# A change to a kernel

A Trainium2 kernel in Tile. Each change is traced through the code before it is run; then its result is given, and at the end why.

## The inputs

From the reference program:

~~~python
D_MODEL = 1024
BATCH = 1
SEQ = 128
DEPTH = 1
DEC_BATCH = 1
DEC_SEQ = 512
PAST_LEN = 128
GRID_W = 64
N_HEADS = 8
HEAD_DIM = 64
D_NA = N_HEADS * HEAD_DIM
D_POOL = 512
POOL_WINDOWS = (2, 4, 8, 16)
N_POOL_GROUPS = len(POOL_WINDOWS)
POOL_GROUP = D_POOL // N_POOL_GROUPS
WIN_H = 8
WIN_W = 16
QB_W = 16
KB_W = 2 * QB_W
NQB = GRID_W // QB_W
D_FF = 2816
CONV_W = 3
Q_BLOCK = 128
EPS = 1e-6
NEG_INF = -1e30
D_IN = D_POOL + 3 * D_NA + 2 * D_MODEL
IN_SPLITS = (D_POOL, D_POOL + D_NA, D_POOL + 2 * D_NA, D_POOL + 3 * D_NA, D_POOL + 3 * D_NA + D_MODEL)
kernel_name = "hybrid_pool_natten_dit_step"
_drawn_inputs = setup_inputs
def setup_inputs(seed: int = 0) -> dict:
    key = jax.random.key(seed)
    ks = jax.random.split(key, 24)
    def nrm(k, shape, scale):
        return jax.random.normal(k, shape, jnp.float32) * scale
    return {
        "x_prompt": nrm(ks[0], (BATCH, SEQ, D_MODEL), 1.0),
        "x_sample": nrm(ks[1], (DEC_BATCH, DEC_SEQ, D_MODEL), 1.0),
        "cache_k": nrm(ks[2], (DEC_BATCH, DEPTH, N_HEADS, PAST_LEN, HEAD_DIM), 1.0),
        "cache_v": nrm(ks[3], (DEC_BATCH, DEPTH, N_HEADS, PAST_LEN, HEAD_DIM), 1.0),
        "c": nrm(ks[4], (DEC_BATCH, D_MODEL), 1.0),
        "c_ctx": nrm(ks[5], (D_MODEL,), 1.0),
        "norm_mix_g": 1.0 + nrm(ks[6], (DEPTH, D_MODEL), 0.1),
        "norm_ffn_g": 1.0 + nrm(ks[7], (DEPTH, D_MODEL), 0.1),
        "w_mod": nrm(ks[8], (DEPTH, D_MODEL, 6 * D_MODEL), 0.5 * D_MODEL ** -0.5),
        "b_mod": nrm(ks[9], (DEPTH, 6 * D_MODEL), 0.02),
        "w_in": nrm(ks[10], (DEPTH, D_MODEL, D_IN), D_MODEL ** -0.5),
        "q_norm_g": 1.0 + nrm(ks[11], (DEPTH, HEAD_DIM), 0.1),
        "k_norm_g": 1.0 + nrm(ks[12], (DEPTH, HEAD_DIM), 0.1),
        "pool_w": nrm(ks[13], (DEPTH, N_POOL_GROUPS, POOL_GROUP, POOL_GROUP), POOL_GROUP ** -0.5),
        "pool_scale": 1.0 + nrm(ks[14], (DEPTH, D_POOL), 0.1),
        "na_rpb": nrm(ks[15], (DEPTH, N_HEADS, 2 * WIN_H - 1, 2 * WIN_W - 1), 0.1),
        "w_pool_proj": nrm(ks[16], (DEPTH, D_POOL, D_MODEL), D_POOL ** -0.5),
        "w_na_proj": nrm(ks[17], (DEPTH, D_NA, D_MODEL), D_NA ** -0.5),
        "w_o": nrm(ks[18], (DEPTH, D_MODEL, D_MODEL), D_MODEL ** -0.5),
        "w_up": nrm(ks[19], (DEPTH, D_MODEL, 2 * D_FF), D_MODEL ** -0.5),
        "ffn_conv_w": nrm(ks[20], (DEPTH, CONV_W, 2 * D_FF), CONV_W ** -0.5),
        "ffn_conv_b": nrm(ks[21], (DEPTH, 2 * D_FF), 0.02),
        "w_down": nrm(ks[22], (DEPTH, D_FF, D_MODEL), D_FF ** -0.5),
    }
def setup_inputs(seed=0):
    import zlib
    import numpy as np
    out = dict(_drawn_inputs(seed))
    spreads = {}
    factors = {'cache_k': 6.131,
     'cache_v': 4.911,
     'q_norm_g': 8.0,
     'pool_scale': 3.989,
     'na_rpb': 8.0,
     'ffn_conv_b': 8.0}
    for name, (base, spread) in spreads.items():
        noise = np.random.default_rng([zlib.crc32(name.encode()), seed]).standard_normal(out[name].shape)
        drawn = base * np.exp(spread * noise) if base else spread * noise
        out[name] = jnp.asarray(drawn.astype(out[name].dtype))
    for name, factor in factors.items():
        out[name] = (out[name] * factor).astype(out[name].dtype)
    return out
~~~

## The kernel

This version passes the check below. Parts that the changes do not touch are left out, as marked.

~~~python
from contextlib import ExitStack
import numpy as np
import concourse.bass as bass
import concourse.tile as tile
from concourse import mybir
from concourse.masks import make_identity
from concourse._compat import with_exitstack
F32 = mybir.dt.float32
F32R = mybir.dt.float32r
AF = mybir.ActivationFunctionType
ALU = mybir.AluOpType
AX = mybir.AxisListType
PSUM = bass.MemoryType.PSUM
P = 128
D = 1024
KT = 8
SEQ = 128
LAT = 512
T = SEQ + LAT
GRID_W = 64
ROWS = 8
NH = 8
DH = 64
DFF = 2816
NF = DFF // P
EPS = 1e-6
NEG = -1e30
WIN_W = 16
WINDOWS = (2, 4, 8, 16)
TC = 644
HB = 322
C_CTX, C_LAT = 1, 131
SRAW = 6
NACC = 5
GF = (2, 1)
NSB = 6
MID = 4
CUT = 256
G0 = 10
GRP = 2
V_C, V_CC = 0, 8
V_BSA, V_BCA, V_BSF, V_BCF = 16, 24, 32, 40
V_GM, V_GF = 48, 56
V_CW, V_CB = 64, 64 + 132
V_PS = V_CB + 44
V_QG, V_KG = V_PS + 4, V_PS + 5
V_BGA, V_BGF = V_PS + 6, V_PS + 14
NV = V_PS + 22
KSTART = (0, 64, 192, 256)
def tok_cols(t):
    return slice(t * P, (t + 1) * P)
@with_exitstack
def body(ctx, tc, A):
    nc = tc.nc
    MULT, ADD, SUB, MIN = ALU.mult, ALU.add, ALU.subtract, ALU.min
    def mm3(out, whi, wlo, xhi, xlo, start, stop):
        nc.tensor.matmul(out, lhsT=whi, rhs=xhi, start=start, stop=False)
        nc.tensor.matmul(out, lhsT=whi, rhs=xlo, start=False, stop=False)
        nc.tensor.matmul(out, lhsT=wlo, rhs=xhi, start=False, stop=stop)
    def pool(stack, name, bufs=1, side="left", space=bass.MemoryType.SB):
        return stack.enter_context(tc.tile_pool(name=name, bufs=bufs, space=space, reuse_waits="tile",
                                                side=side if space == bass.MemoryType.SB else None))
    def two(ap):
        return ap.rearrange("p (a b) -> p a b", a=2)
    const = pool(ctx, "const")
    wp = pool(ctx, "wp")
    ident = const.tile([P, P], F32, name="ident")
    make_identity(nc, ident)
    vec = const.tile([P, NV], F32, name="vec")
    nc.sync.dma_start(vec, A["vec"])
    sel = const.tile([P, 2], F32, name="sel")
    nc.gpsimd.dma_start(sel, A["sel"])
    eps = const.tile([P, 1], F32, name="eps")
    nc.gpsimd.memset(eps, EPS)
    bca1 = const.tile([P, 8], F32, name="bca1")
    mraw = const.tile([P, 4, 2, 8], F32, name="mraw")
    dscr = pool(ctx, "dscr", space=bass.MemoryType.DRAM)
    gscr = dscr.tile([2, 16, P], F32, name="gscr")
    xscr = dscr.tile([P, 5, D], F32, name="xscr")
    qg8 = const.tile([P, 1], F32, name="qg8")
    nc.vector.tensor_scalar(out=bca1[:, 0:8], in0=vec[:, V_BCA:V_BCA + 8], scalar1=1.0, scalar2=None, op0=ADD)
    nc.vector.tensor_scalar(out=qg8, in0=vec[:, V_QG:V_QG + 1], scalar1=DH ** -0.5, scalar2=None, op0=MULT)
    mA = const.tile([P, 2, 8, 2], F32, name="mA")
    mS = const.tile([P, 2, 8, 2], F32, name="mS")
    cz = const.tile([P, 8, 32], F32, name="cz")
    warm = const.tile([P, 1], F32, name="warm")
# ... lines 87 to 91 left out
    PS = pool(ctx, "ps", 3, space=PSUM)
    def ps_acc():
        return PS.tile([P, 512], F32, tag="acc", name="acc", bufs=NACC)
    def ps_small():
        return PS.tile([P, 512], F32, tag="sm", name="sm", bufs=8 - NACC)
    def ps_five():
        return [ps_acc() for _ in range(4)] + [ps_small() if NACC < 5 else ps_acc()]
    pinned = [3]
    def load_raw(src, tp=None):
        r = (tp or wp).tile([P, 1024], F32, tag="raw", name="raw", bufs=SRAW if tp else 3)
        dma = nc.sync.dma_start(r, src)
        if tp or pinned[0] > 0:
            tc.keep_in_program_order(dma)
            pinned[0] -= 0 if tp else 1
        return r
    def split_to(raw, hi, lo):
        nc.scalar.copy(hi, raw)
        nc.vector.tensor_tensor(out=lo, in0=raw, in1=hi.bitcast(F32), op=SUB)
    def load_w(src, own=None):
        r = load_raw(src)
        hi, lo = [(own or wp).tile([P, 1024], F32R, tag=n, name=n, bufs=1 if own else 2) for n in ("whi", "wlo")]
        split_to(r, hi, lo)
        return hi, lo
    def mod_rows(chunk, rp):
        ps = ps_small()
        for half in range(2):
            r = load_raw(A["wm"][2 * chunk + half], rp)
            for k4 in range(4):
                nc.tensor.matmul(ps[32 * k4:32 * k4 + 32, :256], lhsT=cz[:, half * 4 + k4, :],
                                 rhs=r[:, k4 * 256:(k4 + 1) * 256], start=(half == 0), stop=(half == 1))
        rows = rp.tile([P, 256], F32, tag="mrows", name="mrows", bufs=2)
        nc.scalar.copy(rows, ps[:, :256])
        return rows
    def mod_scale_shift(kt, rows):
        ps = ps_small()
        nc.tensor.matmul(ps[:, 0:2], lhsT=rows[:, :P], rhs=sel, start=True, stop=True)
        nc.tensor.matmul(ps[:, 2:4], lhsT=rows[:, P:], rhs=sel, start=True, stop=True)
        nc.vector.tensor_scalar(out=mS[:, 0, kt, :], in0=ps[:, 0:2], scalar1=vec[:, V_BSA + kt:V_BSA + kt + 1],
                                scalar2=None, op0=ADD)
        nc.vector.tensor_scalar(out=mA[:, 0, kt, :], in0=ps[:, 2:4], scalar1=bca1[:, kt:kt + 1],
                                scalar2=vec[:, V_GM + kt:V_GM + kt + 1], op0=ADD, op1=MULT)
    def load_cond(tp):
        crow = tp.tile([P, 2, D], F32, name="crow", bufs=1)
        for c in range(2):
            tc.keep_in_program_order(nc.sync.dma_start(crow[:, c, :], A["cond"][c:c + 1, :].to_broadcast([P, D])))
        tc.keep_in_program_order(nc.scalar.activation(crow, crow, AF.Silu))
        return crow
    def mod_part(part, crow, tp, bufs=2):
        for kt in range(KT):
            r = tp.tile([P, D], F32, name="mw", bufs=bufs)
            nc.sync.dma_start(r, A["wmT"][part * KT + kt])
            p = tp.tile([P, D], F32, name="mp", bufs=1)
            nc.gpsimd.tensor_tensor(out=p, in0=r, in1=crow[:, 0, :], op=MULT)
            nc.gpsimd.tensor_tensor(out=r, in0=r, in1=crow[:, 1, :], op=MULT)
            nc.scalar.activation(p, p, AF.Copy, accum_out=mraw[:, part, 0, kt:kt + 1])
            nc.scalar.activation(r, r, AF.Copy, accum_out=mraw[:, part, 1, kt:kt + 1])
            yield
        v = (V_BSF, V_BCF, V_BGA, V_BGF)[part]
        nc.vector.tensor_tensor(out=mraw[:, part], in0=mraw[:, part],
                                in1=vec[:, v:v + 8].unsqueeze(1).to_broadcast([P, 2, 8]), op=ADD)
        if part == 0:
            nc.vector.tensor_copy(mS[:, 1].rearrange("p k c -> p c k"), mraw[:, 0])
        elif part == 1:
            nc.vector.scalar_tensor_tensor(out=mA[:, 1].rearrange("p k c -> p c k"), in0=mraw[:, 1], scalar=1.0,
                                           in1=vec[:, V_GF:V_GF + 8].unsqueeze(1).to_broadcast([P, 2, 8]),
                                           op0=ADD, op1=MULT)
        else:
            ps = ps_small()
            nc.tensor.transpose(ps[:16, :P], mraw[:, part].rearrange("p c k -> p (c k)"), ident)
            g = tp.tile([16, P], F32, name="grow", bufs=1)
            nc.vector.tensor_copy(g, ps[:16, :P])
            nc.sync.dma_start(gscr[part - 2], g)
    def tok_step(ps, kt, hi, lo, wh, wl):
        for t in range(5):
            xh, xl = hi[:, kt, tok_cols(t)], lo[:, kt, tok_cols(t)]
            nc.tensor.matmul(ps[t], lhsT=xh, rhs=wh, start=(kt == 0), stop=False)
            nc.tensor.matmul(ps[t], lhsT=xh, rhs=wl, start=False, stop=False)
            nc.tensor.matmul(ps[t], lhsT=xl, rhs=wh, start=False, stop=(kt == KT - 1))
    def halves(w, kk):
        return tuple(x[:, kk * 512:(kk + 1) * 512] for x in w)
    def mt_steps(outs, whi, wlo, xhi, xlo, nk, ncol, cut=lambda x, k, c, n: x[:, k, c:c + n]):
        wh = whi.rearrange("p (k c) -> p k c", c=P)
        wl = wlo.rearrange("p (k c) -> p k c", c=P)
        for k in range(nk):
            st, sp = k == 0, k == nk - 1
            for w, x, a, b in ((wh, xhi, True, False), (wh, xlo, False, False), (wl, xhi, False, True)):
                for o, (c, n) in zip(outs, ncol):
                    nc.tensor.matmul(o[:, :n], lhsT=w[:, k], rhs=cut(x, k, c, n), start=st and a, stop=sp and b)
            yield
    def run(steps):
        for _ in steps:
            pass
    est = ExitStack()
    hp = pool(est, "hp")
    hhi = hp.tile([P, KT, T], F32R, name="hhi")
    hlo = hp.tile([P, KT, T], F32R, name="hlo")
    en = ExitStack()
    na = pool(en, "nap", 1, "right").tile([P, 4, T], F32, name="na")
    eatt = ExitStack()
    vp = pool(eatt, "vp", 1, "right")
    VV = vp.tile([P, 10, 512], F32, name="vv")
    V, VS, VX, VC = [VV[:, j, :] for j in range(4)], [VV[:, 4 + j, :] for j in range(4)], VV[:, 8, :], VV[:, 9, :]
# ... lines 194 to 198 left out
    xnT = xp.tile([P, 5, KT, P], F32, name="xnT")
# ... lines 200 to 204 left out
    def load_x(t):
        if t == 0:
            nc.sync.dma_start(xts[0], A["xc"])
        else:
            for hb in range(2):
                nc.sync.dma_start(xts[t][hb * 64:hb * 64 + 64, :], xl_blocks[2 * (t - 1) + hb])
    def load_wv():
        wr.append(load_raw(A["wtok"][len(wr)], sp))
    def split_wv():
        hi = sp.tile([P, 1024], F32R, tag="vhi", name="vhi", bufs=4)
        lo = sp.tile([P, 1024], F32R, tag="vlo", name="vlo", bufs=4)
        r = wr[len(wv)]
        tc.keep_in_program_order(nc.scalar.copy(hi, r))
        nc.gpsimd.tensor_tensor(out=lo, in0=r, in1=hi.bitcast(F32), op=SUB)
        wv.append((hi, lo))
    def normalise(t):
        xt = xts[t]
        ssq = xp.tile([P, 1], F32, tag="ssq", name="ssq", bufs=5)
        nc.scalar.activation(junk[:, t * D:(t + 1) * D], xt, AF.Square, accum_out=ssq)
        std = xp.tile([P, 1], F32, tag="std", name="std", bufs=5)
        nc.scalar.activation(std, ssq, AF.Sqrt, bias=eps, scale=1.0 / D)
        rstd = xp.tile([P, 1], F32, tag="rstd", name="rstd", bufs=5)
# ... lines 227 to 238 left out
    def make_h(kt, c0=0, c1=T):
        hf = xp.tile([P, T], F32, tag="hf", name="hf", bufs=2)
        for c, a, b in ((0, max(c0, SEQ), c1), (1, c0, min(c1, SEQ))):
            if a < b:
                nc.vector.tensor_scalar(out=hf[:, a:b].rearrange("p (t c) -> p t c", c=P),
                                        in0=xnT[:, a // P:b // P, kt, :], scalar1=mA[:, 0, kt, c:c + 1],
                                        scalar2=mS[:, 0, kt, c:c + 1], op0=MULT, op1=ADD)
        nc.scalar.copy(hhi[:, kt, c0:c1], hf[:, c0:c1])
        nc.vector.tensor_tensor(out=hlo[:, kt, c0:c1], in0=hf[:, c0:c1], in1=hhi[:, kt, c0:c1].bitcast(F32), op=SUB)
# ... lines 248 to 267 left out
    for kt in range(KT):
# ... lines 269 to 284 left out
    for t in range(5):
        dst = VX if t == 0 else V[t - 1]
        if t % 2:
            nc.vector.tensor_copy(dst, acc[t])
        else:
            nc.scalar.copy(dst, acc[t])
    nc.gpsimd.dma_start(A["new_v"].rearrange("h s d -> s h d"), VX.rearrange("p (h d) -> p h d", h=NH))
    for j, (a, b) in enumerate(((V[0], V[1]), (V[1], VC), (VC, V[2]), (V[2], V[3]))):
        nc.gpsimd.dma_start(VS[j][0:64], a[64:128])
        nc.gpsimd.dma_start(VS[j][64:128], b[0:64])
    e0.close()
    e2 = ExitStack()
    t1 = pool(e2, "t1p").tile([P, KT, T], F32, name="t1")
    qkp = pool(eatt, "qkp", 2, "right")
    e1 = ExitStack()
    zp = pool(e1, "zp", 2)
    kgb = zp.tile([P, DH], F32, name="kgb", bufs=1)
    nc.gpsimd.dma_start(kgb, A["kg"].to_broadcast([P, DH]))
    KCOL = (640, 0, 128, 384, 512)
    mods = mod_part(0, crow, zp)
    roots = []
    def qk_product(half, mid=None):
        acc = ps_five()
        for u in range(4):
            w = ahead.pop(0) if ahead else load_w(A["wtok"][4 + 4 * half + u])
            for kk in range(2):
                tok_step(acc, 2 * u + kk, hhi, hlo, *halves(w, kk))
            if u == 1 and mid:
                mid()
            next(mods, None)
        ss = zp.tile([P, 5, 8], F32, name="ss", bufs=2)
        zs = []
        for t in range(5):
            z = zp.tile([P, 512], F32, name="z", bufs=5)
            if t % 2:
                nc.vector.tensor_copy(z, acc[t])
            else:
                nc.scalar.copy(z, acc[t])
            sq = zp.tile([P, 512], F32, name="sq", bufs=1)
            nc.vector.tensor_tensor(out=sq, in0=z, in1=z, op=MULT)
            nc.vector.tensor_reduce(out=ss[:, t, :], in_=sq.rearrange("p (h d) -> p h d", h=8), op=ADD, axis=AX.X)
            zs.append(z)
        roots.append(nc.scalar.activation(ss, ss, AF.Sqrt, bias=eps, scale=1.0 / DH).ins)
        rr = zp.tile([P, 5, 8], F32, name="rr", bufs=2)
        nc.vector.reciprocal(rr, ss)
        for t in range(5):
            z3 = zs[t].rearrange("p (h d) -> p h d", h=8)
            nc.vector.tensor_tensor(out=z3, in0=z3, in1=rr[:, t, :].unsqueeze(2).to_broadcast([P, 8, DH]), op=MULT)
            if t == 0:
                nk = zp.tile([P, 4, DH], F32, name="nk", bufs=2)
                nc.gpsimd.tensor_tensor(out=nk, in0=z3[:, 4:8, :],
                                        in1=kgb.unsqueeze(1).to_broadcast([P, 4, DH]), op=MULT)
                nc.gpsimd.dma_start(A["new_k"][4 * half:4 * half + 4].rearrange("h s d -> s h d"), nk)
        return zs
    def qk_transpose(half, zs):
        qhi = qkp.tile([P, 2, T], F32R, name="qhi")
        qlo = qkp.tile([P, 2, T], F32R, name="qlo")
        khi = qkp.tile([P, 2, 768], F32R, name="khi")
        klo = qkp.tile([P, 2, 768], F32R, name="klo")
        ck = zp.tile([P, 2, P], F32, name="ck", bufs=1)
# ... lines 345 to 357 left out
    HG = ((0, 320), (320, 320))
    H2 = ((0, 320), (320, 320))
    def grid(ap):
        return ap.rearrange("p (r hb c) -> p hb r c", r=ROWS, c=8)
    def blocks(ap):
        return ap.rearrange("p (hb r c) -> p hb r c", r=ROWS, c=8)
    def to_grid_order(fn, ctx_dst, lat_dst, ps):
        fn(ctx_dst, ps[0][:, :SEQ])
        d = grid(lat_dst)
        fn(d[:, 0:3], blocks(ps[0][:, SEQ:320]))
        fn(d[:, 3:8], blocks(ps[1][:, :320]))
    def tanh_half(dst, src):
        i = nc.scalar.activation(dst, src, AF.Tanh, scale=0.5).ins
        tc.add_manual_dep(i, roots[-1].name,
                          mybir.DependencyInfo(mybir.DependencyClass.NoSync, mybir.DependencyReason.DATA),
                          reason="one table after the other")
    def gate_steps(block, dst):
        whi, wlo = load_w(A["wmt"][block])
        g = [ps_acc(), ps_acc()]
        yield from mt_steps(g, whi, wlo, hhi, hlo, KT, HG)
        to_grid_order(tanh_half, dst[:, :SEQ], dst[:, SEQ:], g)
    def pool_gates():
        for i in range(KT):
            yield from gate_steps(4 + i, t1[:, i, :])
    gates = pool_gates()
    def gate_fill(n):
        for _ in range(n):
            next(gates, None)
    za = qk_product(0)
    QK = []
    zb = qk_product(1, lambda: QK.append(qk_transpose(0, za)))
    gate_fill(G0)
    QK.append(qk_transpose(1, zb))
    run(mods)
    e1.close()
    e3 = ExitStack()
    at = pool(e3, "at", 3, "right")
    mods = mod_part(1, crow, pool(e3, "ma"), 1)
    zero = at.tile([P, P], F32, name="zero", bufs=1)
    nc.gpsimd.memset(zero, 0.0)
    CHUNKS = ((V[0], V[1], VC), (VS[0], VS[1], VS[2]), (VS[1], VS[2], VS[3]), (VC, V[2], V[3]), (VX,))
    def load_bias(pair, n):
        bias = at.tile([P, 2, 384], F32, name="bias", bufs=2)
        nc.sync.dma_start(bias, A["bias"][n, pair])
        return bias
    def att_scores(pair, n):
        qhi, qlo, khi, klo = QK[pair // 2]
        pl = pair % 2
        nk_ = 128 if n == 4 else 384
        q0, k0 = (0, 640) if n == 4 else ((1 + n) * P, KSTART[n])
        out = []
        if n < 4:
            bias = load_bias(pair, n)
        rs = at.tile([P, 2], F32, name="rs", bufs=4)
        ss = [ps_small(), ps_acc()]
        for i, (a, b) in enumerate(((qhi, khi), (qhi, klo), (qlo, khi))):
            for h in range(2):
                r = slice(h * DH, (h + 1) * DH)
                nc.tensor.matmul(ss[h][:, :nk_], lhsT=a[r, pl, q0:q0 + P], rhs=b[r, pl, k0:k0 + nk_],
                                 start=i == 0, stop=i == 2)
        for h, s in enumerate(ss):
            ns = at.tile([P, 384], F32, name="ns", bufs=NSB)
            mx = at.tile([P, 1], F32, name="mx", bufs=4)
            nc.vector.tensor_tensor_reduce(out=ns[:, :nk_], in0=s[:, :nk_], in1=zero if n == 4 else bias[:, h, :],
                                           scale=-1.0, scalar=3.0e38, op0=ADD, op1=MIN, accum_out=mx)
            nc.scalar.activation(ns[:, :nk_], ns[:, :nk_], AF.Exp, bias=mx, scale=-1.0, accum_out=rs[:, h:h + 1])
            out.append(ns)
        ri = at.tile([P, 2], F32, name="ri", bufs=4)
        nc.vector.reciprocal(ri, rs)
        for h in range(2):
            nc.vector.tensor_scalar(out=out[h][:, :nk_], in0=out[h][:, :nk_], scalar1=ri[:, h:h + 1],
                                    scalar2=None, op0=MULT)
        return out
    def att_transpose(n, probs):
        cs = CHUNKS[n]
        pts = []
        for h in range(2):
            pt = ps_small()
            for i in range(len(cs)):
                nc.tensor.transpose(pt[:, i * P:(i + 1) * P], probs[h][:, i * P:(i + 1) * P], ident)
            w = P * len(cs)
            pT = at.tile([P, 384], F32, name="pT", bufs=4)
            if h == 0:
                nc.scalar.copy(pT[:, :w], pt[:, :w])
            else:
                nc.vector.tensor_copy(pT[:, :w], pt[:, :w])
            pts.append(pT)
        return pts
    def att_values(pair, n, pts):
        cs = CHUNKS[n]
        o = ps_small()
        for i, vt in enumerate(cs):
            for h in range(2):
                hd = (2 * pair + h) * DH
                nc.tensor.matmul(o[h * DH:(h + 1) * DH, :P], lhsT=vt[:, hd:hd + DH], rhs=pts[h][:, i * P:(i + 1) * P],
                                 start=(i == 0), stop=(i == len(cs) - 1))
        if n == 4:
            nc.vector.tensor_copy(na[:, pair, 0:SEQ], o[:, :P])
        else:
            dst = na[:, pair, SEQ:].rearrange("p (r n hb c) -> p n hb r c", r=ROWS, n=4, hb=2)[:, n]
            nc.vector.tensor_copy(dst, o[:, :P].rearrange("p (hb r c) -> p hb r c", hb=2, r=ROWS))
    units = [(p, n) for p in range(4) for n in (4, 0, 1, 2, 3)]
    probs, pts = {}, {}
    for i in range(len(units) + 2):
        if i < len(units):
            probs[i] = att_scores(*units[i])
        if i % 2:
            next(mods, None)
        gate_fill(GF[0])
        if i - 1 in probs:
            pts[i - 1] = att_transpose(units[i - 1][1], probs.pop(i - 1))
        gate_fill(GF[1])
        if i - 2 in pts:
            att_values(*units[i - 2], pts.pop(i - 2))
    run(gates)
    run(mods)
    e3.close()
    eatt.close()
    e4 = ExitStack()
    pl = pool(e4, "pl", 2)
    nhi = pl.tile([P, 4, T], F32R, name="nhi", bufs=1)
    nlo = pl.tile([P, 4, T], F32R, name="nlo", bufs=1)
    ohi = pl.tile([P, 4, T], F32R, name="ohi", bufs=1)
    olo = pl.tile([P, 4, T], F32R, name="olo", bufs=1)
    def mod_parts(*args):
        for part in (2, 3):
            yield from mod_part(part, *args)
    mods = mod_parts(crow, pool(e4, "mv"))
    eg = ExitStack()
    pg = pool(eg, "pg", 2, "right")
    pw = wp.tile([P, 1024], F32, tag="raw", name="raw", bufs=3)[:, :512]
    pwh = pg.tile([P, 512], F32R, name="pwh", bufs=1)
    pwl = pg.tile([P, 512], F32R, name="pwl", bufs=1)
    nc.sync.dma_start(pw, A["pool_w"])
    def pool_group(g):
        whi, wlo = load_w(A["wmt"][g])
        ps = [ps_acc(), ps_acc()]
        run(mt_steps(ps, whi, wlo, hhi, hlo, KT, HG))
        W = 8 + SEQ + 8 + LAT + 8
        pb = pg.tile([P, W], F32, name="pb")
        for a in (0, 8 + SEQ, W - 8):
            nc.gpsimd.memset(pb[:, a:a + 8], 0.0)
        to_grid_order(nc.scalar.copy, pb[:, 8:8 + SEQ], pb[:, 16 + SEQ:W - 8], ps)
        s, lo_, hi_ = pb, 0, W
        for w in WINDOWS[:g + 1]:
            n = pg.tile([P, W], F32, name="win")
            if w == 2:
                a, b = lo_ + 1, hi_
                nc.vector.tensor_tensor(out=n[:, a:b], in0=s[:, a - 1:b - 1], in1=s[:, a:b], op=ADD)
            else:
                q = w // 4
                a, b = lo_ + q, hi_ - q
                nc.vector.tensor_tensor(out=n[:, a:b], in0=s[:, a - q:b - q], in1=s[:, a + q:b + q], op=ADD)
            s, lo_, hi_ = n, a, b
        ic = pg.tile([P, T], F32, name="ic")
        nc.gpsimd.dma_start(ic, A["invc"][g:g + 1, :].to_broadcast([P, T]))
        pd = pg.tile([P, T], F32, name="pd", bufs=1)
        dh_ = pg.tile([P, T], F32R, name="pdh")
        dl = pg.tile([P, T], F32R, name="pdl")
        for c0, c1, o in ((0, SEQ, 8), (SEQ, T, 16)):
            nc.vector.tensor_tensor(out=pd[:, c0:c1], in0=s[:, c0 + o:c1 + o], in1=ic[:, c0:c1], op=MULT)
            nc.vector.tensor_tensor(out=pd[:, c0:c1], in0=pd[:, c0:c1], in1=pb[:, c0 + o:c1 + o], op=SUB)
        split_to(pd, dh_, dl)
        return dh_, dl
    def pool_mix(g, dh_, dl):
        sl = slice(g * P, (g + 1) * P)
        sc = vec[:, V_PS + g:V_PS + g + 1]
        ps = [ps_acc(), ps_acc()]
        run(mt_steps(ps, pwh[:, sl], pwl[:, sl], dh_.unsqueeze(1), dl.unsqueeze(1), 1, H2))
        for (c, n), o in zip(H2, ps):
            oh, ol = ohi[:, g, c:c + n], olo[:, g, c:c + n]
            nc.scalar.activation(oh, o[:, :n], AF.Copy, scale=sc)
            nc.vector.scalar_tensor_tensor(out=ol, in0=o[:, :n], scalar=sc, in1=oh.bitcast(F32), op0=MULT, op1=SUB)
    def gate_na(i):
        t2 = pl.tile([P, T], F32, name="t2", bufs=5)
        run(gate_steps(12 + i, t2))
        return t2
    t2s, pend = {}, None
    for g in range(4):
        d = pool_group(g)
        t2s[g] = gate_na(g)
        if g == 0:
            split_to(pw, pwh, pwl)
        split_to(na[:, g, :], nhi[:, g, :], nlo[:, g, :])
        next(mods, None)
        if pend:
            pool_mix(*pend)
        pend = (g, *d)
    t2s[4] = gate_na(4)
    pool_mix(*pend)
    eg.close()
    en.close()
    ex = ExitStack()
    mp = pool(ex, "mp", 1, "right")
    mhi = mp.tile([P, KT, T], F32R, name="mhi")
    mlo = mp.tile([P, KT, T], F32R, name="mlo")
    def merge(i):
        whi, wlo = load_w(A["wab"][i])
        t2 = t2s.pop(i)
        b = [ps_acc(), ps_acc()]
        run(mt_steps(b, whi[:, 512:], wlo[:, 512:], nhi, nlo, 4, H2))
        a = [ps_acc(), ps_acc()]
        run(mt_steps(a, whi[:, :512], wlo[:, :512], ohi, olo, 4, H2))
        ta = t1[:, i, :]
        for ps, t in ((b, t2), (a, ta)):
            for (c, n), o in zip(H2, ps):
                nc.vector.scalar_tensor_tensor(out=t[:, c:c + n], in0=t[:, c:c + n], scalar=1.0, in1=o[:, :n],
                                               op0=ADD, op1=MULT)
        nc.gpsimd.tensor_tensor(out=ta, in0=ta, in1=t2, op=ADD)
        mh, ml = mhi[:, i, :], mlo[:, i, :]
        nc.scalar.activation(mh, ta, AF.Copy, scale=0.5)
        nc.vector.scalar_tensor_tensor(out=ml, in0=ta, scalar=0.5, in1=mh.bitcast(F32), op0=MULT, op1=SUB)
    for i in range(KT):
        merge(i)
        for _ in range(2):
            next(mods, None)
        if i + 5 < KT:
            t2s[i + 5] = gate_na(i + 5)
    e4.close()
    e2.close()
    ecp.close()
    est.close()
    bp = pool(ctx, "bp")
    b1h = bp.tile([P, KT, HB], F32R, name="b1h")
    b1l = bp.tile([P, KT, HB], F32R, name="b1l")
    b2h = bp.tile([P, 4, HB], F32R, name="b2h")
    b2l = bp.tile([P, 4, HB], F32R, name="b2l")
    eh = ExitStack()
    fp = pool(eh, "fp")
    x1 = fp.tile([P, 5, D], F32, name="x1")
    nc.sync.dma_start(x1[:, 0, :], A["xc"])
    nc.sync.dma_start(x1[:, 1:5, :], A["xl"].rearrange("(t p) d -> p t d", p=P))
    hf = fp.tile([P, KT, 2 * HB], F32, name="hf2")
    for z in (SEQ, 2 * HB - 2):
        nc.gpsimd.memset(hf[:, :, z:z + 2], 0.0)
    gab = fp.tile([P, 2, D], F32, name="gab")
    sq0 = fp.tile([P, 5], F32, name="sq0")
    sq1 = fp.tile([P, 5], F32, name="sq1")
    nc.sync.dma_start(gab, gscr[0].rearrange("(c k) p -> (c k p)", c=2).unsqueeze(0).to_broadcast([P, 2 * D]))
    e5 = ExitStack()
    wo = pool(e5, "wo", 1, "right")
    w1h = wo.tile([P, KT, 512], F32R, name="w1h")
    w1l = wo.tile([P, KT, 512], F32R, name="w1l")
    def residual(ps, t, chunk, sq):
        sl = slice(chunk * 512, (chunk + 1) * 512)
        tmp = fp.tile([P, 512], F32, name="o_t", bufs=2)
        nc.vector.tensor_tensor(out=tmp, in0=ps, in1=gab[:, 1 if t == 0 else 0, sl], op=MULT)
        if chunk == 0:
            nc.gpsimd.tensor_tensor(out=x1[:, t, sl], in0=x1[:, t, sl], in1=tmp, op=ADD)
        else:
            nc.vector.tensor_tensor(out=x1[:, t, sl], in0=x1[:, t, sl], in1=tmp, op=ADD)
        nc.scalar.activation(tmp, x1[:, t, sl], AF.Square, accum_out=sq[:, t:t + 1])
# ... lines 610 to 620 left out
    def out_product(t, mid):
        ps = ps_acc()
        for kt in range(KT):
# ... lines 624 to 631 left out
        std = fp.tile([P, 1], F32, name="std2", bufs=2)
# ... lines 633 to 635 left out
        xn = fp.tile([P, D], F32, name="xn2", bufs=2)
        nc.scalar.activation(xn, x1[:, t, :], AF.Copy, scale=std)
        return xn
    HCOL = ((0, 130), (130, 258), (258, 386), (386, 514), (514, 2 * HB))
# ... lines 640 to 662 left out
    def sums(j0, j1):
        b11, b21 = hf[:, 0:4, j0:j1], hf[:, 4:8, j0:j1]
        b12, b22 = hf[:, 0:4, HB + j0:HB + j1], hf[:, 4:8, HB + j0:HB + j1]
        nc.vector.tensor_tensor(out=b11, in0=b12, in1=b11, op=SUB)
        nc.gpsimd.tensor_tensor(out=b12, in0=b22, in1=b12, op=SUB)
        nc.vector.tensor_tensor(out=b22, in0=b22, in1=b11, op=SUB)
        nc.gpsimd.tensor_tensor(out=b21, in0=b21, in1=b22, op=SUB)
    def split_sums(j0, j1):
        for ks, c in ((slice(4, 8), HB), (slice(0, 4), 0), (slice(0, 4), HB), (slice(4, 8), 0)):
            i = TI[ks.start, c]
            split_to(hf[:, ks, c + j0:c + j1], th[:, i:i + 4, j0:j1], tl[:, i:i + 4, j0:j1])
    TI = {(4, HB): 0, (0, 0): 4, (0, HB): 8, (4, 0): 12}
    J = ((0, 64), (64, 192), (192, HB))
# ... lines 676 to 682 left out
    e6 = ExitStack()
    tp = pool(e6, "tp", 1, "right")
    th = tp.tile([P, 16, HB], F32R, name="th")
    tl = tp.tile([P, 16, HB], F32R, name="tl")
    fw = pool(e6, "fw", 1, "right")
    B11, B21, B22 = (b1h[:, 0:4], b1l[:, 0:4]), (b1h[:, 4:8], b1l[:, 4:8]), (b2h, b2l)
    T2, T1, T3, T4 = [(th[:, i:i + 4], tl[:, i:i + 4]) for i in (0, 4, 8, 12)]
    H2C = HB - 2
    AC = TC - 2
    us = {n: [fw.tile([P, TC], F32, name=f"u{n}{j}") for j in range(b)] for n, b in (("a", 2), ("g", 1))}
    for u in us["a"] + us["g"]:
        for a in (0, TC - 1):
            nc.gpsimd.memset(u[:, a:a + 1], 0.0)
    def product(ps, w, x, cs, start=False):
        (wh, wl), (xh, xl) = w, x
        for k in range(4):
            c = slice(k * P, (k + 1) * P)
            for a, b, first, last in ((wh, xh, k == 0, False), (wh, xl, False, False), (wl, xh, False, k == 3)):
                nc.tensor.matmul(ps[:, cs], lhsT=a[:, c], rhs=b[:, k, cs], start=start and first, stop=last,
                                 skip_group_check=not start)
    def halves_of(w):
        return [tuple(x[:, i * 512:(i + 1) * 512] for x in w) for i in range(2)]
    ups = {}
    def up_a(f):
        ra, rg = load_raw(A["wup"][f]), load_raw(A["wup"][NF + f])
        a11, a12, a21, a22 = ra[:, :512], ra[:, 512:], rg[:, :512], rg[:, 512:]
        hi, lo = [wp.tile([P, 1024], F32R, tag=x, name=x, bufs=2) for x in ("whi", "wlo")]
        split_to(ra, hi, lo)
        A11, A12 = halves_of((hi, lo))
        pa, pb = ps_acc(), ps_acc()
        product(pa, A11, B11, slice(0, HB), start=True)
        product(pb, A12, B21, slice(0, HB), start=True)
        p1 = fw.tile([P, HB], F32, name="p1", bufs=1)
        nc.scalar.copy(p1, pa[:, :HB])
        nc.vector.tensor_tensor(out=us["a"][f % 2][:, 1:1 + HB], in0=pb[:, :HB], in1=p1, op=ADD)
        s = fw.tile([P, 4, 512], F32, name="ws", bufs=1)
        nc.gpsimd.tensor_tensor(out=s[:, 1], in0=a21, in1=a22, op=ADD)
        nc.gpsimd.tensor_tensor(out=s[:, 0], in0=s[:, 1], in1=a11, op=SUB)
        nc.gpsimd.tensor_tensor(out=s[:, 2], in0=a11, in1=a21, op=SUB)
        nc.gpsimd.tensor_tensor(out=s[:, 3], in0=a12, in1=s[:, 0], op=SUB)
        ups[f] = pa, s, a22
    def up_w(f):
        pa, s, a22 = ups.pop(f)
        w = []
        for tp_, src, n in ((fw, s[:, 0:2].rearrange("p a b -> p (a b)"), 1024),
                            (wp, s[:, 2:4].rearrange("p a b -> p (a b)"), 1024), (fw, a22, 512)):
            e = "" if tp_ is wp else "2" if n == 1024 else "3"
            hi, lo = [tp_.tile([P, n], F32R, tag=x + e, name=x + e, bufs=2 if tp_ is wp else 1) for x in ("whi", "wlo")]
            split_to(src, hi, lo)
            w += halves_of((hi, lo)) if n == 1024 else [(hi, lo)]
        ups[f] = pa, w
    def products_b(pa, pc, w, ua, ug, j0, j1):
        S2, S1, S3, S4, A22 = w
        cs, n0, n1 = slice(j0, j1), j0, min(j1, H2C)
        c2, h1, h2 = slice(n0, n1), slice(1 + j0, 1 + j1), slice(1 + HB + n0, 1 + HB + n1)
        product(pa, S2, T2, cs)
        u2 = fw.tile([P, H2C], F32, name="u2", bufs=1)[:, c2]
        nc.scalar.copy(u2, pa[:, c2])
        product(pc, S1, T1, c2, start=True)
        p5 = fw.tile([P, H2C], F32, name="p5", bufs=1)[:, c2]
# ... lines 743 to 756 left out
    fr = pool(e6, "fr", 2, "right")
    acc = fr.tile([P, 5, D], F32, name="acc", bufs=1)
    gfb = fr.tile([P, 2, D], F32, name="gfb", bufs=1)
    nc.sync.dma_start(gfb, gscr[1].rearrange("(c k) p -> (c k p)", c=2).unsqueeze(0).to_broadcast([P, 2 * D]))
    def conv(i, u):
        w = [vec[:, V_CW + 3 * i + j:V_CW + 3 * i + j + 1] for j in range(3)]
        a = fr.tile([P, AC], F32, name="cv", bufs=3)
        nc.scalar.activation(a, u[:, 1:1 + AC], AF.Identity, scale=w[1], bias=vec[:, V_CB + i:V_CB + i + 1])
        nc.vector.scalar_tensor_tensor(out=a, in0=u[:, 0:AC], scalar=w[0], in1=a, op0=MULT, op1=ADD)
        nc.vector.scalar_tensor_tensor(out=a, in0=u[:, 2:2 + AC], scalar=w[2], in1=a, op0=MULT, op1=ADD)
        return a
    def up_b(f):
        pa, w = ups.pop(f)
        pc = ps_acc()
        ua, ug = us["a"][f % 2], us["g"][0]
        for j in ((0, 192), (192, HB)) if f == 0 else ((0, HB),):
# ... lines 773 to 776 left out
        else:
            hi = fr.tile([P, AC], F32R, name="ahi", bufs=3)
            lo = fr.tile([P, AC], F32R, name="alo", bufs=3)
        nc.scalar.activation(a, a, AF.Silu)
        (nc.vector if f == NF - 1 else nc.gpsimd).tensor_tensor(out=a, in0=a, in1=b, op=MULT)
        split_to(a, hi, lo)
        return hi, lo
    NG = NF // GRP
    GATED = NG - 2
    def down_weights(g):
        ws, gated = [], []
        last = g == NG - 1
        for j in range(GRP):
            r = load_raw(A["wdn"][g * GRP + j])
            if last:
                w = [x.rearrange("p a b -> p (a b)")[:, j * D:(j + 1) * D] for x in (b1h, b1l)]
            else:
                w = [fr.tile([P, D], F32R, name=n, bufs=2) for n in ("dhi", "dlo")]
            split_to(r, *w)
            ws.append(w)
            if last:
                r2 = wp.tile([P, D], F32, tag="raw", name="raw", bufs=3)
                nc.gpsimd.tensor_tensor(out=r2, in0=r, in1=gfb[:, 0, :], op=MULT)
                w = [wp.tile([P, D], F32R, tag=n, name=n, bufs=2) for n in ("whi", "wlo")]
                split_to(r2, *w)
                gated.append(w)
        return ws, gated
    def down_group(g, xs, ws, gated):
        last = g == NG - 1
        for t in range(5):
            c0 = 0 if t == 0 else C_LAT - 1 + (t - 1) * P
            n = CUT if last and t == 4 else 512
            for c in range(0, D, n):
                sl = slice(c, c + n)
                ps = ps_small()[:, :n]
                for j, (hi, lo) in enumerate(gated if last and t else ws):
                    xh, xl = [x[:, c0:c0 + P] for x in xs[j]]
                    nc.tensor.matmul(ps, lhsT=xh, rhs=hi[:, sl], start=(j == 0), stop=False)
                    nc.tensor.matmul(ps, lhsT=xh, rhs=lo[:, sl], start=False, stop=False)
                    nc.tensor.matmul(ps, lhsT=xl, rhs=hi[:, sl], start=False, stop=(j == GRP - 1))
                o = acc[:, t, sl]
                gate = gfb[:, 1 if t == 0 else 0, sl]
                if g == 0:
                    nc.vector.tensor_copy(o, ps)
                elif last and t == 0:
                    tmp = fr.tile([P, 512], F32, name="y_t", bufs=1)
                    nc.vector.tensor_tensor(out=tmp, in0=ps, in1=gate, op=MULT)
                    nc.vector.tensor_tensor(out=o, in0=o, in1=tmp, op=ADD)
                else:
                    nc.vector.tensor_tensor(out=o, in0=ps, in1=o, op=ADD)
                if g == GATED:
                    nc.gpsimd.tensor_tensor(out=o, in0=o, in1=gate, op=MULT)
                    xr = fr.tile([P, 512], F32, name="xr", bufs=2)
                    nc.sync.dma_start(xr, xscr[:, t, sl])
                    (nc.gpsimd if t < 2 else nc.vector).tensor_tensor(out=o, in0=o, in1=xr, op=ADD)
                if last:
                    dst = A["yc"] if t == 0 else A["yl"][(t - 1) * P:t * P, :]
                    nc.sync.dma_start(dst[:, sl], o)
    pend = []
    for f in range(NF):
        if f + 1 < NF:
            up_a(f + 1)
        nxt = up_b(f)
        if f + 1 < NF:
            up_w(f + 1)
        g = f // GRP - 1
        if f >= NF - 2:
            pend.append(nxt)
            continue
        if f % GRP == 0 and g >= 0:
            down_group(g, pend, *down_weights(g))
            pend = []
        pend.append(nxt)
    down_group(NG - 2, pend[:GRP], *down_weights(NG - 2))
    down_group(NG - 1, pend[GRP:], *down_weights(NG - 1))
    e6.close()
def _layout(inp):
    f = lambda n: np.asarray(inp[n])
    col = lambda a: a.reshape(-1, P).T
    a = {}
    a["xc"] = f("x_prompt")[0]
# ... lines 858 to 860 left out
    cols = [col(f("c")[0]), col(f("c_ctx")), col(bm[0]), col(bm[1]), col(bm[3]), col(bm[4]),
            col(f("norm_mix_g")[0]), col(f("norm_ffn_g")[0]),
            cw.reshape(3, 2 * NF, P).transpose(2, 1, 0).reshape(P, 6 * NF), col(f("ffn_conv_b")[0]),
            col(f("pool_scale")[0]),
            np.concatenate([f("q_norm_g")[0]] * 2)[:, None], np.concatenate([f("k_norm_g")[0]] * 2)[:, None],
            col(bm[2]), col(bm[5])]
    a["vec"] = np.concatenate(cols, axis=1)
# ... lines 868 to 921 left out
_OUTS = {"yc": (SEQ, D), "yl": (LAT, D), "new_k": (NH, SEQ, DH), "new_v": (NH, SEQ, DH)}
def kernel(**inputs):
# ... lines 924 to 927 left out
    for name, a in _layout(inputs).items():
        a = np.ascontiguousarray(a)
        arrays["in_" + name] = a
        aps[name] = nc.dram_tensor("in_" + name, a.shape, mybir.dt.from_np(a.dtype), kind="ExternalInput").ap()
    for name, shape in _OUTS.items():
        aps[name] = nc.dram_tensor("out_" + name, shape, F32, kind="ExternalOutput").ap()
# ... lines 934 to 938 left out
~~~

## The check

Each version is built for the chip and then run in the instruction-level simulator with its race detector on. The run must end, and the outputs must be finite and agree with the reference within bounds. A version can fail by a data race, a semaphore race, a deadlock, NaN or inf, wrong values, a read of memory that it has not written, or a refusal by the build. The simulator fills memory that was never written with NaN and refuses most reads of bytes that still belong to an earlier tile. Tile gives a tile its slot at its first write; tiles of one tag take their slots in the order in which the code first writes them, while other ready work may be reordered; a deadlock over slots is found when the kernel is built.

## Change 1, to the kernel above

~~~diff
--- before.py
+++ after.py
@@ -136,16 +136,15 @@
             tc.keep_in_program_order(nc.sync.dma_start(crow[:, c, :], A["cond"][c:c + 1, :].to_broadcast([P, D])))
         tc.keep_in_program_order(nc.scalar.activation(crow, crow, AF.Silu))
         return crow
-    def mod_part(part, crow, tp, bufs=2):
+    def mod_part(part, crow, tp):
         for kt in range(KT):
-            r = tp.tile([P, D], F32, name="mw", bufs=bufs)
+            r = tp.tile([P, D], F32, name="mw", bufs=2)
             nc.sync.dma_start(r, A["wmT"][part * KT + kt])
-            p = tp.tile([P, D], F32, name="mp", bufs=1)
-            nc.gpsimd.tensor_tensor(out=p, in0=r, in1=crow[:, 0, :], op=MULT)
-            nc.gpsimd.tensor_tensor(out=r, in0=r, in1=crow[:, 1, :], op=MULT)
-            nc.scalar.activation(p, p, AF.Copy, accum_out=mraw[:, part, 0, kt:kt + 1])
-            nc.scalar.activation(r, r, AF.Copy, accum_out=mraw[:, part, 1, kt:kt + 1])
-            yield
+            p = tp.tile([P, D], mybir.dt.bfloat16, name="mp", bufs=1)
+            for c, o in ((0, p), (1, r)):
+                nc.vector.tensor_tensor_reduce(out=o, in0=r, in1=crow[:, c, :], scale=1.0, scalar=0.0, op0=MULT,
+                                               op1=ADD, accum_out=mraw[:, part, c, kt:kt + 1])
+                yield
         v = (V_BSF, V_BCF, V_BGA, V_BGF)[part]
         nc.vector.tensor_tensor(out=mraw[:, part], in0=mraw[:, part],
                                 in1=vec[:, v:v + 8].unsqueeze(1).to_broadcast([P, 2, 8]), op=ADD)
@@ -311,7 +310,8 @@
                 tok_step(acc, 2 * u + kk, hhi, hlo, *halves(w, kk))
             if u == 1 and mid:
                 mid()
-            next(mods, None)
+            for _ in range(2):
+                next(mods, None)
         ss = zp.tile([P, 5, 8], F32, name="ss", bufs=2)
         zs = []
         for t in range(5):
@@ -392,7 +392,10 @@
     e1.close()
     e3 = ExitStack()
     at = pool(e3, "at", 3, "right")
-    mods = mod_part(1, crow, pool(e3, "ma"), 1)
+    def mod_parts(parts, *args):
+        for part in parts:
+            yield from mod_part(part, *args)
+    mods = mod_parts((1, 2), crow, pool(e3, "ma"))
     zero = at.tile([P, P], F32, name="zero", bufs=1)
     nc.gpsimd.memset(zero, 0.0)
     CHUNKS = ((V[0], V[1], VC), (VS[0], VS[1], VS[2]), (VS[1], VS[2], VS[3]), (VC, V[2], V[3]), (VX,))
@@ -424,11 +427,10 @@
             out.append(ns)
         ri = at.tile([P, 2], F32, name="ri", bufs=4)
         nc.vector.reciprocal(ri, rs)
-        for h in range(2):
-            nc.vector.tensor_scalar(out=out[h][:, :nk_], in0=out[h][:, :nk_], scalar1=ri[:, h:h + 1],
-                                    scalar2=None, op0=MULT)
-        return out
-    def att_transpose(n, probs):
+        rb = at.tile([P, 2, DH], F32, name="rb", bufs=2)
+        nc.scalar.copy(rb, ri.unsqueeze(2).to_broadcast([P, 2, DH]))
+        return out, rb
+    def att_transpose(n, probs, rb):
         cs = CHUNKS[n]
         pts = []
         for h in range(2):
@@ -442,8 +444,8 @@
             else:
                 nc.vector.tensor_copy(pT[:, :w], pt[:, :w])
             pts.append(pT)
-        return pts
-    def att_values(pair, n, pts):
+        return pts, rb
+    def att_values(pair, n, pts, rb):
         cs = CHUNKS[n]
         o = ps_small()
         for i, vt in enumerate(cs):
@@ -451,24 +453,28 @@
                 hd = (2 * pair + h) * DH
                 nc.tensor.matmul(o[h * DH:(h + 1) * DH, :P], lhsT=vt[:, hd:hd + DH], rhs=pts[h][:, i * P:(i + 1) * P],
                                  start=(i == 0), stop=(i == len(cs) - 1))
+        nc.tensor.transpose(o[:, P:2 * P], rb.rearrange("p a b -> p (a b)"), ident)
+        r = at.tile([P, P], F32, name="rt", bufs=2)
+        nc.scalar.copy(r, o[:, P:2 * P])
         if n == 4:
-            nc.vector.tensor_copy(na[:, pair, 0:SEQ], o[:, :P])
+            nc.vector.tensor_tensor(out=na[:, pair, 0:SEQ], in0=o[:, :P], in1=r, op=MULT)
         else:
             dst = na[:, pair, SEQ:].rearrange("p (r n hb c) -> p n hb r c", r=ROWS, n=4, hb=2)[:, n]
-            nc.vector.tensor_copy(dst, o[:, :P].rearrange("p (hb r c) -> p hb r c", hb=2, r=ROWS))
+            nc.vector.tensor_tensor(out=dst, in0=o[:, :P].rearrange("p (hb r c) -> p hb r c", hb=2, r=ROWS),
+                                    in1=r.rearrange("p (hb r c) -> p hb r c", hb=2, r=ROWS), op=MULT)
     units = [(p, n) for p in range(4) for n in (4, 0, 1, 2, 3)]
     probs, pts = {}, {}
     for i in range(len(units) + 2):
         if i < len(units):
             probs[i] = att_scores(*units[i])
-        if i % 2:
-            next(mods, None)
+        next(mods, None)
         gate_fill(GF[0])
         if i - 1 in probs:
-            pts[i - 1] = att_transpose(units[i - 1][1], probs.pop(i - 1))
+            pts[i - 1] = att_transpose(units[i - 1][1], *probs.pop(i - 1))
         gate_fill(GF[1])
         if i - 2 in pts:
-            att_values(*units[i - 2], pts.pop(i - 2))
+            att_values(*units[i - 2], *pts.pop(i - 2))
+        next(mods, None)
     run(gates)
     run(mods)
     e3.close()
@@ -479,10 +485,7 @@
     nlo = pl.tile([P, 4, T], F32R, name="nlo", bufs=1)
     ohi = pl.tile([P, 4, T], F32R, name="ohi", bufs=1)
     olo = pl.tile([P, 4, T], F32R, name="olo", bufs=1)
-    def mod_parts(*args):
-        for part in (2, 3):
-            yield from mod_part(part, *args)
-    mods = mod_parts(crow, pool(e4, "mv"))
+    mods = mod_part(3, crow, pool(e4, "mv"))
     eg = ExitStack()
     pg = pool(eg, "pg", 2, "right")
     pw = wp.tile([P, 1024], F32, tag="raw", name="raw", bufs=3)[:, :512]
@@ -539,7 +542,6 @@
         if g == 0:
             split_to(pw, pwh, pwl)
         split_to(na[:, g, :], nhi[:, g, :], nlo[:, g, :])
-        next(mods, None)
         if pend:
             pool_mix(*pend)
         pend = (g, *d)
@@ -693,13 +695,14 @@
     for u in us["a"] + us["g"]:
         for a in (0, TC - 1):
             nc.gpsimd.memset(u[:, a:a + 1], 0.0)
+    upped = [None]
     def product(ps, w, x, cs, start=False):
         (wh, wl), (xh, xl) = w, x
         for k in range(4):
             c = slice(k * P, (k + 1) * P)
             for a, b, first, last in ((wh, xh, k == 0, False), (wh, xl, False, False), (wl, xh, False, k == 3)):
-                nc.tensor.matmul(ps[:, cs], lhsT=a[:, c], rhs=b[:, k, cs], start=start and first, stop=last,
-                                 skip_group_check=not start)
+                upped[0] = nc.tensor.matmul(ps[:, cs], lhsT=a[:, c], rhs=b[:, k, cs], start=start and first,
+                                            stop=last, skip_group_check=not start).ins
     def halves_of(w):
         return [tuple(x[:, i * 512:(i + 1) * 512] for x in w) for i in range(2)]
     ups = {}
@@ -782,7 +785,7 @@
         split_to(a, hi, lo)
         return hi, lo
     NG = NF // GRP
-    GATED = NG - 2
+    GATED = NG - 3
     def down_weights(g):
         ws, gated = [], []
         last = g == NG - 1
@@ -808,7 +811,7 @@
             n = CUT if last and t == 4 else 512
             for c in range(0, D, n):
                 sl = slice(c, c + n)
-                ps = ps_small()[:, :n]
+                ps = (ps_acc if g >= NG - 2 and (c // 512 + t) % 2 else ps_small)()[:, :n]
                 for j, (hi, lo) in enumerate(gated if last and t else ws):
                     xh, xl = [x[:, c0:c0 + P] for x in xs[j]]
                     nc.tensor.matmul(ps, lhsT=xh, rhs=hi[:, sl], start=(j == 0), stop=False)
@@ -818,17 +821,17 @@
                 gate = gfb[:, 1 if t == 0 else 0, sl]
                 if g == 0:
                     nc.vector.tensor_copy(o, ps)
-                elif last and t == 0:
-                    tmp = fr.tile([P, 512], F32, name="y_t", bufs=1)
+                elif g > GATED and (t == 0 or not last):
+                    tmp = fr.tile([P, 512], F32, tag="xr", name="xr", bufs=3)
                     nc.vector.tensor_tensor(out=tmp, in0=ps, in1=gate, op=MULT)
-                    nc.vector.tensor_tensor(out=o, in0=o, in1=tmp, op=ADD)
+                    nc.gpsimd.tensor_tensor(out=o, in0=o, in1=tmp, op=ADD)
                 else:
                     nc.vector.tensor_tensor(out=o, in0=ps, in1=o, op=ADD)
                 if g == GATED:
                     nc.gpsimd.tensor_tensor(out=o, in0=o, in1=gate, op=MULT)
-                    xr = fr.tile([P, 512], F32, name="xr", bufs=2)
+                    xr = fr.tile([P, 512], F32, tag="xr", name="xr", bufs=3)
                     nc.sync.dma_start(xr, xscr[:, t, sl])
-                    (nc.gpsimd if t < 2 else nc.vector).tensor_tensor(out=o, in0=o, in1=xr, op=ADD)
+                    nc.vector.tensor_tensor(out=o, in0=o, in1=xr, op=ADD)
                 if last:
                     dst = A["yc"] if t == 0 else A["yl"][(t - 1) * P:t * P, :]
                     nc.sync.dma_start(dst[:, sl], o)
@@ -847,8 +850,10 @@
             down_group(g, pend, *down_weights(g))
             pend = []
         pend.append(nxt)
-    down_group(NG - 2, pend[:GRP], *down_weights(NG - 2))
-    down_group(NG - 1, pend[GRP:], *down_weights(NG - 1))
+    w2, w1 = down_weights(NG - 2), down_weights(NG - 1)
+    with tc.issue_after(upped[0]):
+        down_group(NG - 2, pend[:GRP], *w2)
+    down_group(NG - 1, pend[GRP:], *w1)
     e6.close()
 def _layout(inp):
     f = lambda n: np.asarray(inp[n])
~~~

### Trace

1. Hunks in order.
 - `mod_part`: drops `bufs`, makes `mp` bf16, replaces two Pool products and two ACT sums by two `tensor_tensor_reduce`. It yields once per `c`, so 16 times a part.
 - `qk_product`: two `next(mods)` per `u`.
 - `mods` in e3 covers parts 1 and 2; `ma` holds `mw` x2, `mp`, `grow`.
 - `att_scores` / `att_transpose` / `att_values`: normalisation moves to a transposed `rb` (bufs 2), columns 128-255 of bank `o`, and `rt` (bufs 2).
 - Attention loop: two `next(mods)` per trip.
 - e4: `mods = mod_part(3, ...)`, and the `next(mods, None)` in the pool loop is removed.
 - `product` records `upped[0]`.
 - `GATED` = 8; `down_group` alternates PSUM tags, and `xr` (bufs 3) absorbs `y_t`.
 - Tail: both `down_weights` first, group 9 under `issue_after`.

2. The new reduce. The operands are `r` and `crow` in SBUF, on VectorE. The attention code uses the same call with `scale=-1.0`, `op1=MIN`. With `scale=1.0, scalar=0.0, op0=MULT, op1=ADD` it sums products into F32 `mraw`. Is bf16 `p` read by anyone? No line reads it, and the second call writes `r` in place. The accumulator is F32, and the Trainium skill gives VectorE's compute as FP32 internally. No wrong value is shown here.

3. Part 0 count. Trips: 2 halves x 4 `u` x 2 = 16 calls, which reach the 16th yield. The tail (bias add, copy into `mS[:, 1]`) needs the 17th resume. `run(mods)` before `e1.close()` supplies it.

4. Parts 1 and 2 count. There are 22 trips x 2 = 44 calls against 32 yields. Call 17 runs part 1's tail; call 33, the first in trip i=16, runs part 2's tail, which ends `nc.sync.dma_start(gscr[part - 2], g)`, that is `gscr[0]`. `run(mods)` also follows. Its `ps_small` tile is freed by the copy to `g`.

5. Space in attention, in bytes from printed tiles, 32-byte padding: const 3264, wp 28672, hp 40960, na 10240, vp 20480, t1 20480, qkp 45056, crow 8192. `at`: zero 512, bias 6144, ns 9216, pT 6144, rs/mx/ri 384, rb 1024, rt 1024 = 24448. `ma`: 8192 + 2048 + 512 = 10752. The sum is 212544 against about 212,800 (about 208 KiB). It fits by about 300 bytes on the printed tiles; unprinted tiles cannot be added, so a small doubt remains.

6. `rb` with bufs 2. Trip 2 writes rb(2) in `att_scores(2)` before the code reads rb(0) in `att_values(0)`. Is that a cycle? rb(2) waits for the release of rb(0), which needs the transpose of rb(0). That needs `o`, which follows ss(2), pt(1) h0 and h1 in tag `sm`. ss(2) is freed by the reduce, and the pt tiles by copies to `pT` (4 slots: units 0 and 1). `ns` has 6 slots for units 0, 1, 2. None of these reads rb(2), so reordering lets the transpose go first. No cycle follows from the printed lines.

7. Bank `o`. The matmuls fill columns 0-127 and close with `stop`; the transpose then writes columns 128-255. Could the transpose, clearing bits over the bank, fall inside the accumulation? By the Trainium skill's PSUM page a `first_mm` clears the whole bank's bits in its quadrants, so order matters. Two TensorE instructions on one bank of one tensor keep queue order under Tile, and matmuls run in program order. ACT reads `o[:, P:2 * P]` into `r`; VectorE reads `o[:, :P]` and needs `r`, so the two reads are ordered. VectorE has one PSUM input. `rb` transposed gives ri[q, h] at partition (h, d), matching `o`, and both operands use the same `(hb r c)` view.

8. Part 3 count in e4. `mods = mod_part(3, crow, pool(e4, "mv"))`. The pool loop no longer advances it. The only remaining advance is in the merge loop:
 `for i in range(KT): merge(i)` with `for _ in range(2): next(mods, None)`.
 i=0: calls 1 and 2 stop at (kt0, c0) and (kt0, c1). i=3: calls 7 and 8 stop at kt3. i=7: calls 15 and 16 stop at (kt7, c0) and (kt7, c1). The generator is suspended at its 16th and last yield. Call 17 would run the tail. The loop ends, then `e4.close()` follows with no `run(mods)`.
 The old count confirms the difference: parts 2 and 3 had 8 yields each, and 4 + 16 = 20 calls passed the 17 needed.

9. What the missed tail contained: for part 3, the add of `V_BGF`, `nc.tensor.transpose`, the copy to `g`, and `nc.sync.dma_start(gscr[part - 2], g)` with index 1. Does another printed line write `gscr[1]`? The only write to `gscr` is that one; part 2 writes index 0. The left-out lines after e4 cannot usefully resume this generator, as its tail takes `grow` from the closed pool `mv`.

10. The reader: `nc.sync.dma_start(gfb, gscr[1].rearrange(...)...)`. All 2048 values of `gfb` come from DRAM nobody wrote, which the simulator fills with NaN. `gfb` then enters `o * gate` at group 8, `tmp = ps * gate` at group 9, and `r2 = r * gfb[:, 0, :]` for the last weights. Every row of `yc` and `yl` is reached. No slot is held by an earlier tile here: `gscr` is one live tile whose second half is simply unwritten.

11. Remaining places. `issue_after`: the last `product` call is in `up_b(21)`, before group 9, so the edge points backwards. `down_weights(10)` writes `b1h`, `b1l`, `whi`, `wlo` and raw slots; group 9 holds `dhi`/`dlo` (2 each), so no slot is shared. The last reads of `b1h` by printed lines are in `up_a(21)`, ahead in program order.

12. Gating arithmetic. f=18 runs group 8 = GATED: sum times gate plus x. Group 9 adds ps times gate; group 10 does so for t=0 and uses gated weights for t>0. The formula is sound; `xr` tiles are all [128, 512] F32, and the t=4 cut of 256 takes the `else` branch. Each add is ordered by its data.

13. Weighing. The sum in step 5 and the `rb` reuse in step 6 are tight but close. Step 8 is certain on every schedule: one resume short, `gscr[1]` is never written. The cause is a read of unwritten DRAM; since such memory is filled with NaN rather than refused, the forecast is NaN appearing in `gfb` and everything after it.

Verdict before the run: it produces NaN or inf (chance of passing: 3 in 100).

### Result

The version produced NaN or inf.

~~~text
NonfiniteError: gscr_76 has 262144 nan elements, 100%
~~~

## Trying a fix

Step 8 found this fault. The 262144 elements are the [P, 2 * D] broadcast read of gscr[1] into gfb, 128 x 2048, and 100% is the missed tail of mod_part(3). The generator needs its 17th resume; run(mods) before e4.close() supplies it while mv is open.

~~~diff
--- before.py
+++ after.py
@@ -576,4 +576,5 @@
         if i + 5 < KT:
             t2s[i + 5] = gate_na(i + 5)
+    run(mods)
     e4.close()
     e2.close()
~~~

The 17th resume adds V_BGF, transposes mraw and writes gscr[1] before the code's read into gfb, so Tile has a write for that read to wait on. The tail takes one ps_small bank and grow, 512 bytes in mv, whose mw and bf16 mp need 2048 bytes less than the old pair. The remaining risk is a fault hidden behind the NaN, in the gating of groups 8 to 10 or in the late down-projection order; steps 11 and 12 found none. Chance of passing: 91 in 100.

The patched version passed the check.

The run confirms that the 17th resume was what was missing; the patched version was not run on a chip. The patch cures the fault and gives up no part of the change. Its tail follows the last merge in program order; restoring the pool loop's `next(mods, None)` would give 4 + 16 = 20 resumes and place it earlier, which no run tested. The pass proves no hunk alone.

## Why change 1 failed

The deciding rule comes from the code: a Python generator runs past its last yield only when resumed again, so 16 yields need 17 resumes before the tail is emitted. Before the change parts 2 and 3 had 8 yields each and received 4 + 16 = 20 resumes, above the 17 needed. The fault is not the simulator's alone (not run on a chip): there too nothing would write part 3's values to `gscr[1]`, so `gfb` would not hold them.

The trace in hindsight. Step 8 decided it, with 16 resumes against the 17 needed; steps 9 and 10 follow it to the unwritten `gscr[1]` and its reader. The place of the report differs from the forecast: step 13 expected NaN in `gfb` and after it, while the message names `gscr`, the source of that read.

The results settle that the build accepted the kernel, so the space doubt of step 5 and the slot-cycle question of step 6 did not end it; the patched version keeps both and passed. Step 9 guessed that left-out lines do not resume the generator, and step 11 rested on partly printed `up_b` and `products_b`. The message supports the first, and the pass is consistent with the second.

To carry over. When a change alters how often a generator yields or who advances it, count the resumes against the yields plus one, and check that code after the last yield, such as the `gscr` write, is drained before its pool closes.
